# A change to a kernel

A Trainium2 kernel in raw Bass. Each change is traced through the code before it is run; then its result is given, and at the end why.

## The inputs

From the reference program:

~~~python
D_MODEL = 1024
BATCH = 1
SEQ = 1024
DEPTH = 1
CHUNK = 64
Q_BLOCK = 128
GMLP_BLOCK = 128
A_GROUPS = 4
A_GDIM = 64
A_WIDTH = A_GROUPS * A_GDIM
B_HEADS = 4
B_QK_DIM = 64
B_V_DIM = 2 * B_QK_DIM
B_WIDTH = B_HEADS * B_V_DIM
C_HEADS = 4
C_HEAD_DIM = 64
C_WIDTH = C_HEADS * C_HEAD_DIM
IDX_HEADS = 8
IDX_DIM = 32
TOPK_MAX = 256
MIX_WIDTH = A_WIDTH + B_WIDTH + C_WIDTH
FFN_HIDDEN = -(-8 * D_MODEL // (3 * 256)) * 256
OFF_A_U = 0
OFF_A_V = OFF_A_U + A_WIDTH
OFF_B_Q = OFF_A_V + A_WIDTH
OFF_B_K = OFF_B_Q + B_HEADS * 2 * B_QK_DIM
OFF_B_V = OFF_B_K + B_HEADS * 2 * B_QK_DIM
OFF_C_Q = OFF_B_V + B_WIDTH
OFF_C_K = OFF_C_Q + C_WIDTH
OFF_C_V = OFF_C_K + C_WIDTH
OFF_I_Q = OFF_C_V + C_WIDTH
OFF_I_K = OFF_I_Q + IDX_HEADS * IDX_DIM
OFF_I_W = OFF_I_K + IDX_DIM
IN_WIDTH = OFF_I_W + IDX_HEADS
DEEPNORM_ALPHA = (2 * DEPTH) ** 0.25
DEEPNORM_BETA = (8 * DEPTH) ** -0.25
LN_EPS = 1e-5
A_HEADS = 8
A_HEAD_DIM = D_MODEL // 16
A_WIDTH_2 = A_HEADS * A_HEAD_DIM
def setup_inputs(seed=0):
    out = dict(first_inputs(seed))
    for name, value in second_inputs(seed + 1).items():
        if name != "x":
            out[name + "_2"] = value
    return out
def setup_inputs(seed=0):
    import zlib
    import numpy as np
    out = dict(_drawn_inputs(seed))
    spreads = {}
    factors = {'gmlp_b_s': 3.56,
     'gmlp_ln_g': 7.953,
     'gmlp_ln_b': 29.178,
     'lam_q1': 57.376,
     'lam_k2': 98.488,
     'diff_subln_g': 3.348,
     'ln2_b': 2.683,
     'g_mix_post_2': 3.891,
     'g_ff_pre_2': 3.719,
     'g_ff_post_2': 4.078,
     'b_f_2': 64.0,
     'pool_scale_2': 3.222,
     'lam_k1': 5.859}
    for name, (base, spread) in spreads.items():
        noise = np.random.default_rng([zlib.crc32(name.encode()), seed]).standard_normal(out[name].shape)
        drawn = base * np.exp(spread * noise) if base else spread * noise
        out[name] = jnp.asarray(drawn.astype(out[name].dtype))
    for name, factor in factors.items():
        out[name] = (out[name] * factor).astype(out[name].dtype)
    return out
~~~

## The kernel

This version passes the check below. Parts that the changes do not touch are left out, as marked.

~~~python
from contextlib import ExitStack
import concourse.bass as bass
from concourse import mybir
F32 = mybir.dt.float32
F32R = mybir.dt.float32r
I32 = mybir.dt.int32
BF16 = mybir.dt.bfloat16
ALU = mybir.AluOpType
ACT = mybir.ActivationFunctionType
AX = mybir.AxisListType
P = 128
S = 1024
D = 1024
NB = S // P
KT = D // P
# ... lines 16 to 19 left out
NEG = -8e30
ALPHA = 2.0 ** 0.25
EPS_LN = 1e-5
# ... lines 23 to 27 left out
SLOPES = [2.0 ** (-2.0 * (h + 1)) for h in range(4)]
POOL_WINDOWS = (2, 4, 8, 16)
A_U, B_Q, B_V, C_Q, C_V, I_Q, I_K, I_W = 0, 512, 1536, 2048, 2560, 2816, 3072, 3104
V2, FL2, Z2, GL2 = 1024, 1536, 1544, 2568
N_ADA = 6 * D // P
RING, PARTS = 4, 3
HALF_PARTS = 2 * PARTS
SCORE_UNITS = [(b, h) for b in range(2, NB) for h in range(8)]
HALVES = (0, 1)
# ... lines 37 to 41 left out
def whole(n, dmas=1):
# ... lines 43 to 48 stand in the diff
    order = [(plain, j) for j in range(n_plain)]
    order += [(turns, i) for i in range(4, NB)]
# ... lines 51 to 56 stand in the diff
    "turn_x": ([], [None] * 4),
    "cqk": (whole(2), [0, 1]),
    "cv": (whole(4, 2), [None, None, None, 3]),
    "auv": (whole(4), [None, None, None, 3]),
# ... lines 61 to 68 stand in the diff
    "out1": (split(8), [None, None, None, 7]),
# ... lines 70 to 88 left out
    "down2": (down_steps(FFT // 2), []),
# ... lines 90 to 96 stand in the diff
    ORDER += [("sum1", half)] + [("down1", half * FT + k) for k in range(FT)]
# ... lines 98 to 110 left out
class Ledger:
    def __init__(self):
# ... lines 113 to 116 left out
        slot_free, half_free = [None] * RING, [None] * HALF_PARTS
        n_loads = n_parts = n_units = n_halves = 0
        for stage, i in ORDER:
# ... lines 120 to 126 stand in the diff
                n_loads += 1
                if kind == "seven":
                    slot_free[s] = ("low", stage, 7 * i + (5, 7)[c])
# ... lines 130 to 139 left out
                if kind:
                    assert n_halves % 2 == 0
                    self.part_before[stage, i, c] = half_free[2 * q:2 * q + 2]
# ... lines 143 to 149 stand in the diff
                    self.halves[stage, 7 * i + m] = (r, half_free[r])
                    half_free[r] = ("product", stage, 7 * i + m + 1)
                    n_halves += 1
# ... lines 153 to 160 left out
    def slot(self, stage, i, c):
        return self.chunks[stage, i, c][0]
    def loaded(self, stage, i, c):
        return self.chunks[stage, i, c][1]
    def slot_uses(self, stage, i, c):
        return self.chunks[stage, i, c][2]
    def part(self, stage, i, c):
        return self.chunks[stage, i, c][3]
    def part_uses(self, stage, i, c):
        return self.chunks[stage, i, c][4]
# ... lines 171 to 174 left out
    def pair(self, stage, i, u):
        return self.units[stage, i, u][0]
    def pair_uses(self, stage, i, u):
        return self.units[stage, i, u][1]
    def full(self, stage, i, u):
# ... lines 180 to 182 left out
        s, _, uses, q, part_uses, _, is_split = self.chunks[stage, i, chunk]
        return ("parts_used", q, part_uses + 1) if is_split else ("weights_used", s, uses + 1)
def program(nc, t, out):
    L = Ledger()
    with ExitStack() as ctx:
        def sem(name):
            return ctx.enter_context(nc.semaphore(name))
        KB = 256
        END = 186 * KB
        arena = ctx.enter_context(nc.sbuf_tensor("arena", [P, END], F32))
        arena_base = nc.sbuf_base - END * 4
        def view(kb, *dims):
            n = 1
            for d in dims:
                n *= d
            a = arena[:, int(kb * KB):int(kb * KB) + n]
            names = "abcd"[:len(dims)]
            if len(dims) > 1:
                a = a.rearrange(f"p ({' '.join(names)}) -> p {' '.join(names)}",
                                **{x: d for x, d in zip(names[1:], dims[1:])})
            return a
        def rounded(name, kb, *dims):
            return nc.alloc_sbuf_tensor_at(name, [P, *dims], F32R, offset=arena_base + kb * 1024)
        def alias(name, kb, *dims):
            return nc.alloc_sbuf_tensor_at(name, [P, *dims], F32, offset=arena_base + kb * 1024)
        def small(name, *shape):
            return ctx.enter_context(nc.sbuf_tensor(name, list(shape), F32))
        xT = view(0, KT, S)
        mix = view(0, NB, 512)
        oT = nc.alloc_sbuf_tensor_at("oT", [P, 2, S], F32, offset=arena_base + 16 * 1024)
        x_tok = view(32, NB, D)
        bqkT = view(32, 8, S)
        mixT_high, mixT_low = rounded("mixT_high", 32, KT, S), rounded("mixT_low", 120, KT, S)
# ... lines 216 to 223 left out
        score = {b: arena[:, score_off[b]:score_off[b] + P * (b + 1)] for b in range(2, NB)}
        bv = view(97, NB, 512)
        cvw = view(113, NB, 264)
        iqT = view(121.5, 2, S)
# ... lines 228 to 234 stand in the diff
        probT = view(158, 2, NB, P)
# ... lines 236 to 242 stand in the diff
        w_high, w_low = w_parts[:, :, 0, :], w_parts[:, :, 1, :]
# ... lines 244 to 259 left out
        fl, lsf_a, lsf_b = view(16, S), view(20, S), view(24, S)
# ... lines 261 to 295 left out
        ring = small("ring", P, 4, 1024)
        ident = small("ident", P, P)
        causal8 = small("causal8", P, P)
        wsT = small("wsT", P, 4, P)
        pool_w = small("pool_w", P, 2, P)
        misc = small("misc", P, 440)
        at = [0]
# ... lines 303 to 312 left out
        enough, ties = cut(6), cut(6)
        trial, reject = cut(6).bitcast(I32), cut(6).bitcast(I32)
        lam_s, lam_e, neglam = cut(2), cut(2), cut(1)
# ... lines 316 to 318 left out
        o_ssq = cut(32)
# ... lines 320 to 322 left out
        vstat = view(163.25, 3, 32)
# ... lines 324 to 326 left out
        PS = ctx.enter_context(nc.psum_tensor("PS", [P, 8, 512], F32))
        def pair(p):
            return PS[:, 2 * p:2 * p + 2, :]
# ... lines 330 to 339 left out
        weights_used = [sem(f"weights_used{s}") for s in range(RING)]
        parts_used = [sem(f"parts_used{q}") for q in range(PARTS)]
        weights_high = sem("weights_high")
        psum_full = [sem(f"psum_full{p}") for p in range(4)]
        psum_free = [sem(f"psum_free{p}") for p in range(4)]
# ... lines 345 to 349 left out
        consts_loaded = sem("consts_loaded")
# ... lines 351 to 366 stand in the diff
        xres_loaded = sem("xres_loaded")
# ... lines 368 to 385 left out
        xhat_made = [sem("xhat_made"), sem("xhat2_made")]
# ... lines 387 to 396 stand in the diff
        x3_made, out_made, out_stored = sem("x3_made"), sem("out_made"), sem("out_stored")
        class Sevens:
            def __init__(self, stage, g0, t0, p0, s0, n, x_high, x_low, t_high, t_low, temps, sums):
# ... lines 400 to 415 left out
            def part(self, n):
                q, e = divmod(L.half(self.stage, n), 2)
                return w_high[:, q, 512 * e:512 * e + 512], w_low[:, q, 512 * e:512 * e + 512]
# ... lines 419 to 572 left out
        class DownSevens:
# ... lines 574 to 599 left out
            def part(self, n):
                q, e = divmod(L.half(self.stage, n), 2)
                return w_high[:, q, 512 * e:512 * e + 512], w_low[:, q, 512 * e:512 * e + 512]
# ... lines 603 to 654 left out
            def add_hidden(self, dve, n):
# ... lines 656 to 662 left out
                if p == 2:
                    ins = dve.tensor_tensor(s, s, raw, ALU.add)
                elif p == 3:
                    ins = dve.tensor_tensor(s, s, raw, ALU.subtract)
                else:
                    ins = dve.tensor_tensor(raw if p == 4 else s, raw, s, ALU.subtract)
# ... lines 669 to 683 left out
            def add_weights(self, dve, n):
# ... lines 685 to 690 left out
                if p == 5:
                    ins = dve.tensor_tensor(raw, t, raw, ALU.subtract)
                elif p == 6:
                    ins = dve.tensor_tensor(t, t, raw, ALU.subtract)
                else:
                    ins = dve.tensor_tensor(t, raw, t, ALU.subtract)
# ... lines 697 to 793 left out
            def slot(self, u, m):
                return 2 * (u % 3) + m
# ... lines 796 to 964 left out
        def tok(b):
# ... lines 966 to 972 stand in the diff
# ... lines 973 to 997 left out
# ... lines 998 to 1005 stand in the diff
            g, half = divmod(u, 2)
            if u == 0:
                pe.wait_ge(pool_w_loaded, 64)
# ... lines 1009 to 1052 left out
        def weights_here(pe, stage, i, c):
            pe.wait_ge(weights_loaded[L.slot(stage, i, c)], L.loaded(stage, i, c))
        def split_here(pe, stage, i, c):
            pe.wait_ge(weights_used[L.slot(stage, i, c)], L.slot_uses(stage, i, c) + 1)
        def pair_here(pe, stage, i, u):
            if L.pair_uses(stage, i, u):
                pe.wait_ge(psum_free[L.pair(stage, i, u)], L.pair_uses(stage, i, u))
        def freed(eng, stage, i, u):
            eng.wait_ge(psum_free[L.pair(stage, i, u)], L.pair_uses(stage, i, u) + 1)
        def all_pairs_free(eng, stage, i=0):
# ... lines 1063 to 1065 left out
        def unit_here(eng, stage, i, u):
            kind, n, value = L.full(stage, i, u)
            eng.wait_ge({"weights_used": weights_used, "parts_used": parts_used, "psum_full": psum_full}[kind][n], value)
        def strip(of, b):
            return of[:, 2 * (b % 4):2 * (b % 4) + 2, 512 * (b // 4):512 * (b // 4) + 512]
        def half_of(h):
            return slice(512 * h, 512 * h + 512)
        def ada(pe, j):
# ... lines 1074 to 1084 left out
            mm.then_inc(weights_used[s], 1)
        def rows_out(act, g):
            last = 4 * g + 3
            act.wait_ge(weights_used[L.slot("ada", 0, last)], L.slot_uses("ada", 0, last) + 1)
            if g >= 1:
                act.wait_ge(ada_stored, 16 * g)
# ... lines 1091 to 1122 stand in the diff
                pair_here(pe, stage, 0, b)
                for k in range(tiles):
                    mm = pe.transpose(PS[:, 2 * p + k // 4, (k % 4) * P:(k % 4 + 1) * P], source(b, k), ident[:, :])
                mm.then_inc(psum_full[p], 1)
        def turn_tiles(pe, stage, i, source, apart=1):
# ... lines 1128 to 1134 left out
        def feature_tile(pe, stage, i, c, u, bank, h, x_high, x_low, tile_here=None, order=range(KT)):
# ... lines 1136 to 1146 left out
        def feature_tiles_split(pe, stage, i, h, x_high, x_low, tile_here=None):
# ... lines 1148 to 1155 left out
        def out_product(pe, stage, h, x_high, x_low, at, tile_here=None):
# ... lines 1157 to 1171 left out
        def _(pe):
# ... lines 1173 to 1220 left out
            for n, (b, h) in enumerate(SCORE_UNITS):
# ... lines 1222 to 1228 left out
                mm.then_inc(psum_full[p], 1)
                if n % 3 == 2:
                    for _ in range(1 if b < 5 else 2):
                        cqk_step(step)
# ... lines 1233 to 1248 stand in the diff
                p = L.pair("gmlp", 0, g // 2)
# ... lines 1250 to 1253 left out
                if g % 2 == 1:
                    mm.then_inc(psum_full[p], 1)
# ... lines 1256 to 1404 left out
        def _(act):
# ... lines 1406 to 1408 left out
            def link():
                act.wait_ge(act_chain, act_links[0])
            def copy_features(stage, i, dest, at=0):
                for c in range(len(STAGES[stage][0])):
                    p = L.pair(stage, i, c)
                    unit_here(act, stage, i, c)
                    act.copy(dest[:, at + c, :], flat(p)).then_inc(psum_free[p], 1)
            def copy_tiles(stage, h, u, dest):
                p = L.pair(stage, h, u)
                unit_here(act, stage, h, u)
                act.copy(dest[:, 2 * u:2 * u + 2, half_of(h)], pair(p)).then_inc(psum_free[p], 1)
# ... lines 1420 to 1466 left out
            def xhat_half(h):
                act.wait_ge(rms_rstd[0], h + 1)
                act.wait_ge(x2_stored, 16 * 4 * (h + 1))
                for b in range(4 * h, 4 * h + 4):
                    act.activation(y1[:, b, :], y1[:, b, :], ACT.Copy, scale=rstd[:, b:b + 1]).then_inc(xhat_made[0], 1)
            for b in range(NB):
                p = L.pair("turn_x", b // 4, b % 4)
                unit_here(act, "turn_x", b // 4, b % 4)
# ... lines 1475 to 1482 stand in the diff
                act.copy(iqT[:, c, :] if c < 2 else ikT[:, :], flat(p)).then_inc(psum_free[p], 1)
            for u in range(4):
                p = L.pair("cv", 0, u)
                unit_here(act, "cv", 0, u)
                act.copy(cvw[:, 2 * u:2 * u + 2, :], pair(p)[:, :, 0:264]).then_inc(psum_free[p], 1)
            def copy_cqk(i, c):
                p = L.pair("cqk", i, c)
                unit_here(act, "cqk", i, c)
                act.copy(cqkT[:, 2 * i + c, :], flat(p)).then_inc(psum_free[p], 1)
            for n, (b, h) in enumerate(SCORE_UNITS):
                p = L.pair("score", 0, n)
                unit_here(act, "score", 0, n)
                if n >= 2:
                    act.wait_ge(score_added, n - 1)
                act.activation(relu[:, n % 2, 0:P * (b + 1)], flat(p)[:, 0:P * (b + 1)], ACT.Relu
# ... lines 1498 to 1526 stand in the diff
            sparse.act(act)
# ... lines 1528 to 1705 left out
            for slot in range(2):
                act.wait_ge(hid_stored[slot], STORED2)
            for h in HALVES:
                for u in range(4):
                    copy_tiles("z2", h, u, z2T)
# ... lines 1711 to 1720 stand in the diff
            for r in (slice(0, 8), slice(64, 72)):
                act.copy(cum_r[r, :], fl[0:8, :]).then_inc(cum_high, 1)
# ... lines 1723 to 1725 left out
            def branch(i):
                act.wait_ge(merged_made, i + 1)
                act.copy(mergedT_high[:, i % KT, :], mergedT[:, i % KT, :]).then_inc(merged_high_made, 1)
# ... lines 1729 to 1892 left out
            for u in range(4):
# ... lines 1894 to 1899 left out
                act.activation(rstd[:, b:b + 1], rstd[:, b:b + 1], ACT.Sqrt, scale=1.0 / D).then_inc(rms_sqrt[3], 1)
        links = [0]
        @block.vector
        def _(dve):
            def link():
                links[0] += 1
                dve.wait_ge(dve_chain, links[0])
# ... lines 1907 to 1923 stand in the diff
                freed(dve, "cv", 0, u)
            do(dve.tensor_scalar(cvw[:, :, 256:264], cvw[:, :, 256:264], 1.0 / 16, None, ALU.mult))
            for n, (b, h) in enumerate(SCORE_UNITS):
# ... lines 1927 to 1929 left out
                if h == 0:
                    dve.tensor_scalar(score[b], relu[:, n % 2, 0:N], wcol, None, ALU.mult).then_inc(score_added, 1)
                else:
                    dve.wait_ge(score_added, n)
                    dve.scalar_tensor_tensor(out=score[b], in0=relu[:, n % 2, 0:N], scalar=wcol, in1=score[b],
                                             op0=ALU.mult, op1=ALU.add).then_inc(score_added, 1)
            dve.wait_ge(score_added, len(SCORE_UNITS))
            blocks = range(2, NB)
            for b in blocks:
                dve.memset(score[b][0:64, P * b + 64:P * b + P], FORBIDDEN).then_inc(topk_step, 1)
            steps = [len(blocks)]
            def stepped(ins):
# ... lines 1942 to 1955 stand in the diff
                count(g, ALU.is_ge, lambda n: 0.0)
            for bit in range(31, -1, -1):
# ... lines 1958 to 1963 stand in the diff
                    if bit == 31:
                        stepped(dve.tensor_scalar(trial[:, cols], reject[:, cols], 2 ** 30, None, ALU.bitwise_xor))
# ... lines 1966 to 1969 left out
# ... lines 1970 to 1975 stand in the diff
                rank = ranks[:, 0:N]
                T, left = guess(column[b]), ties[:, column[b]:column[b] + 1]
                stepped(dve.tensor_scalar(tested[b], score[b], T, None, ALU.is_equal))
                dve.wait_ge(topk_step, steps[0])
# ... lines 1980 to 1996 left out
            do(dve.tensor_scalar(vstat[:, 0, :], vstat[:, 0, :], 1.0 / 64, None, ALU.mult))
            do(dve.tensor_tensor(vg, vg, over(vstat[:, 0, :]), ALU.subtract))
# ... lines 1999 to 2006 stand in the diff
            dve.tensor_tensor(av, av, aln[:, 1:2, :].to_broadcast([P, NB, 256]), ALU.add).then_inc(v_normed, 1)
            for g in range(4):
# ... lines 2009 to 2012 left out
                ins = dve.scalar_tensor_tensor(out=ug, in0=PS[:, 2 * p + g % 2, :].rearrange("p (b c) -> p b c", c=64),
                                               scalar=bs_col[:, g:g + 1], in1=ug, op0=ALU.add, op1=ALU.mult)
# ... lines 2015 to 2022 stand in the diff
                for b in ((2 * u, 2 * u + 1) if u < 4 else ()):
                    do(dve.tensor_tensor(o_sq[:, 4 * (b % 4):4 * (b % 4) + 4, :], o_heads[b], o_heads[b], ALU.mult))
# ... lines 2025 to 2033 stand in the diff
# ... lines 2034 to 2284 left out
            for h in HALVES:
                p = L.pair("fl2", h, 0)
                unit_here(dve, "fl2", h, 0)
                dve.tensor_scalar(lsf_a[0:8, half_of(h)], PS[0:8, 2 * p, :], b_f[0:8, 0:1], None, ALU.add
                                  ).then_inc(psum_free[p], 1)
# ... lines 2290 to 2296 stand in the diff
            for g in range(2):
# ... lines 2298 to 2300 left out
                for tap in (1, 0):
                    back = 2 - tap
                    do(dve.scalar_tensor_tensor(out=y[:, back:S], in0=u[:, 0:S - back],
                                                scalar=conv_w[:, 2 * tap + g:2 * tap + g + 1], in1=y[:, back:S],
# ... lines 2305 to 2311 stand in the diff
            do(dve.tensor_tensor_scan(fl[0:8, :], lsf_b[0:8, :], lsf_a[0:8, :], 0.0, ALU.mult, ALU.add))
            dve.memset(cum_r[:, :].bitcast(F32), 0.0).then_inc(cum_done, 1)
# ... lines 2314 to 2479 left out
        def _(pool):
            def split_weight(stage, i, c):
                s, q = L.slot(stage, i, c), L.part(stage, i, c)
                pool.wait_ge(weights_loaded[s], L.loaded(stage, i, c))
                for before in L.part_before[stage, i, c]:
                    part_here(pool, before)
                pool.tensor_scalar(w_high[:, q, :], ring[:, s, :], 1.0, 1.0, ALU.mult, ALU.mult
                                   ).then_inc(weights_high, 1)
                pool.wait_ge(weights_high, L.splits_before(stage, i, c) + 1)
                pool.tensor_tensor(w_low[:, q, :], ring[:, s, :], w_high[:, q, :].bitcast(F32),
                                   ALU.subtract).then_inc(weights_used[s], 1)
# ... lines 2491 to 2500 left out
            def column(name, width=P):
                return t[name].rearrange("a (k p) -> p (a k)", p=width)
            links = [0]
            def do(ins):
                links[0] += 1
                ins.then_inc(pool_chain, 1)
                pool.wait_ge(pool_chain, links[0])
            do(pool.memset(ident[:, :], 0.0))
            pool.affine_select(out=ident[:, :], in_=ident[:, :], compare_op=ALU.not_equal, fill=1.0, base=0,
                               pattern=[[-1, P]], channel_multiplier=1).then_inc(ident_made, 1)
# ... lines 2511 to 2518 stand in the diff
            for dst, name in ((g_mix_pre, "g_mix_pre_2"), (g_ff_pre, "g_ff_pre_2"), (g_mix_post, "g_mix_post_2"),
# ... lines 2520 to 2529 left out
            assert loads == N_CONSTS
# ... lines 2531 to 2542 stand in the diff
                split_weight("out1", 0, k)
# ... lines 2544 to 2546 left out
            for g in range(2):
                pool.iota(pool_inv[:, g, :], pattern=[[1, 16]], base=1, channel_multiplier=0,
                          allow_small_or_imprecise_dtypes=True).then_inc(counts_made, 1)
# ... lines 2550 to 2597 left out
        def _(sp):
# ... lines 2599 to 2609 left out
            def feature_tile_load(stage, i, c, w, column):
                slot_free(stage, i, c)
                load(stage, i, c, ring[:, L.slot(stage, i, c), :].rearrange("p (k n) -> p k n", k=KT),
                     w.rearrange("(k p) n -> p k n", p=P)[:, :, column:column + P])
            def two_tile_load(stage, i, c, w, at):
                slot_free(stage, i, c)
                load(stage, i, c, ring[:, L.slot(stage, i, c), :].rearrange("p (k n) -> p k n", k=2),
                     w.rearrange("(k p) n -> p k n", p=P)[:, 2 * c:2 * c + 2, at:at + 512])
# ... lines 2618 to 2637 left out
            for i in range(2):
                for c in range(2):
# ... lines 2640 to 2650 stand in the diff
                for k in range(KT):
                    row_tile_load("out1", h, k, t["w_out"][0], k)
# ... lines 2653 to 2658 left out
            def hidden1(n):
                h, k = divmod(n, FT)
                at = h * PLAIN1 + k // 2 if k < 2 * PLAIN1 else k
# ... lines 2662 to 2748 left out
~~~

## The check

Each version is built for the chip and then run in the instruction-level simulator with its race detector on. The run must end, and the outputs must be finite and agree with the reference within bounds. A version can fail by a data race, a semaphore race, a deadlock, NaN or inf, wrong values, a read of memory that it has not written, or a refusal by the build. The simulator fills memory that was never written with NaN and refuses most reads of bytes that still belong to an earlier tile. The race detector takes semaphore waits and drains, with what follows from them, as order. Queue order serves between TensorE's matmuls and transposes, except in the row-tile case below; on another engine it does not order a compute instruction's write after an earlier compute instruction's read, whatever the distance. It also counts as data races, when nothing orders them, two engines on one PSUM bank and 32-partition quadrant, reads included; two matmuls from different row tiles of one tiling mode into one bank and quadrant; and two Pool instructions in which different Q7 cores both read or both write the same 16 partitions, the cores being counted from each operand's start partition. A wait on an engine's compute instruction covers its earlier compute instructions. Most reads of SBUF or PSUM bytes last written under another tensor's name are refused, padding included.

## Change 1, to the kernel above

~~~diff
--- before.py
+++ after.py
@@ -43,6 +43,8 @@
     return [(dmas, False)] * n
 def split(n):
     return [(1, True)] * n
+def alternate(n):
+    return [(1, "two")] * n
 def sevens(n):
     return [(1, "seven")] * n
 def ffn_order(plain, seven, turns, n_plain, n_seven):
@@ -51,6 +53,9 @@
     order += [(plain, n_plain + j) for j in range(n_plain)]
     return order + [(seven, g) for g in range(n_seven)]
 WEIGHT_SUMS, HIDDEN_SUMS, POOL_LOWS = (2, 3, 5, 6), (2, 3, 4, 5), (0, 1, 4)
+TOPK_GROUPS = ((7, 2, 3), (6, 5, 4))
+ACT_SUMS = (5, 6, 7)
+topk_column = {b: 3 * g + n for g, group in enumerate(TOPK_GROUPS) for n, b in enumerate(group)}
 def down_steps(n_k):
     return [(1, "down")] * (7 * n_k)
 STAGES = {
@@ -61,8 +66,8 @@
     "turn_ws": ([], [None]),
     "score": ([], [None] * len(SCORE_UNITS)),
     "gmlp": ([], [None, None]),
-    "bqk": (whole(4), [0, 1, 2, 3]),
-    "bv": (whole(4), [None, None, None, 3]),
+    "bqk": (alternate(8), [1, 3, 5, 7]),
+    "bv": (alternate(4), [None, 3]),
     "ada": (whole(N_ADA), []),
     "turn_mix": ([], [None] * NB),
     "turn_mod": ([], [None]),
@@ -90,7 +95,7 @@
     "end": ([], []),
 }
 ORDER = [("turn_x", 0), ("idx", 0), ("turn_x", 1), ("idx", 1), ("cv", 0), ("cqk", 0), ("score", 0), ("cqk", 1), ("auv", 0), ("turn_ws", 0),
-         ("bqk", 0), ("bqk", 1), ("bv", 0), ("gmlp", 0), ("ada", 0), ("turn_mix", 0), ("out1", 0), ("turn_mod", 0), ("out1", 1)]
+         ("bqk", 0), ("bv", 0), ("bqk", 1), ("bv", 1), ("gmlp", 0), ("ada", 0), ("turn_mix", 0), ("out1", 0), ("turn_mod", 0), ("out1", 1)]
 ORDER += [("turn_x1", b) for b in range(4)]
 ORDER += ffn_order("up1", "seven1", "turn_x1", PLAIN1, SEVENS1)
 for half in HALVES:
@@ -120,7 +125,7 @@
             chunks, units = STAGES[stage] if stage != "idx" else IDX[i]
             self.pairs_at[stage, i] = list(pairs)
             for c, (dmas, kind) in enumerate(chunks):
-                s, q = n_loads % RING, n_halves // 2 % PARTS
+                s, q = n_loads % RING, 1 + n_parts % 2 if kind == "two" else n_halves // 2 % PARTS
                 loads[s] += 16 * dmas
                 self.chunks[stage, i, c] = (s, loads[s], uses[s], q, parts[q], n_parts, kind)
                 self.slot_before[stage, i, c] = slot_free[s]
@@ -143,7 +148,7 @@
                     parts[q] += 1
                     half_free[2 * q:2 * q + 2] = [("part", q, parts[q])] * 2
                     n_parts += 1
-                    n_halves += 2
+                    n_halves += 0 if kind == "two" else 2
             if chunks and chunks[0][1] == "seven":
                 for m in range(7):
                     r = n_halves % HALF_PARTS
@@ -228,7 +233,9 @@
         ikT = view(129.5, S)
         ident16 = view(142, P // 2).bitcast(BF16)
         relu = view(133.5, 2, S)
-        ranks = view(165.5, S)
+        ranks = view(164, S)
+        bqkT_r, xT_r = rounded("bqkT_r", 32, KT, S), rounded("xT_r", 0, KT, S)
+        x_here = alias("x_here", 0, KT, S)
         tested_all = view(121.5, 2112).bitcast(BF16)
         tested = {b: tested_all[:, mask_at[b]:mask_at[b] + P * (b + 1)] for b in range(2, NB)}
         prob = [view(kb, S) for kb in (121.5, 125.5, 129.5, 133.5, 24, 28)]
@@ -236,7 +243,7 @@
         probT_c = view(32, 2, NB, 2 * P)
         ws_tok = view(159, 4, P)
         v_sq = view(121.5, NB * 4, 64)
-        dist = view(165.5, S)
+        dist, behind = view(164, S), view(158, P)
         bias8 = view(169.5, 4, S)
         o_sq = view(48, 16, P)
         w_parts = rounded("w_parts", 160, PARTS, 2, 1024)
@@ -351,16 +358,16 @@
         ws_loaded, ws_masked = sem("ws_loaded"), sem("ws_masked")
         ident_made = sem("ident_made")
         dist_made = sem("dist_made")
+        xin_high, xin_low = sem("xin_high"), sem("xin_low")
         bias_made = sem("bias_made")
-        lam_sums = sem("lam_sums")
-        lam_exps = sem("lam_exps")
+        lam_step = sem("lam_step")
         c_act_made = sem("c_act_made")
         ada_done = sem("ada_done")
         ada_rows, ada_stored = sem("ada_rows"), sem("ada_stored")
         v_normed = sem("v_normed")
-        norm_var = sem("norm_var")
-        norm_sqrt = sem("norm_sqrt")
+        norm_step = sem("norm_step")
         score_added = sem("score_added")
+        topk_masked, topk_summed = sem("topk_masked"), sem("topk_summed")
         topk_step, topk_done = sem("topk_step"), sem("topk_done")
         ident16_made = sem("ident16_made")
         mix_done = sem("mix_done")
@@ -387,10 +394,10 @@
         h_shifted = [sem("h_shifted"), sem("h2_shifted")]
         h_high_made = [sem("h_high_made"), sem("h2_high_made")]
         h_made = [sem("h_made"), sem("h2_made")]
-        fl_exp, fl_ln, cum_done = sem("fl_exp"), sem("fl_ln"), sem("cum_done")
+        fl_step, cum_done = sem("fl_step"), sem("cum_done")
         selw_made, counts_made = sem("selw_made"), sem("counts_made")
         cum_high, cum_split, causal_row_made = sem("cum_high"), sem("cum_split"), sem("causal_row_made")
-        pool_w_loaded, pool_w_zeroed = sem("pool_w_loaded"), sem("pool_w_zeroed")
+        pool_w_loaded = sem("pool_w_loaded")
         pooled, pool_mixed, br_bc_made = sem("pooled"), sem("pool_mixed"), sem("br_bc_made")
         merged_made, merged_high_made, merged_split = sem("merged_made"), sem("merged_high_made"), sem("merged_split")
         ones_made, diag_made = sem("ones_made"), sem("diag_made")
@@ -966,7 +973,7 @@
             return slice(b * P, (b + 1) * P)
         def b_bias(u, m):
             h, b = heads4[u]
-            return bias8[:, h, P * (NB - 1 - b):S], bias_made, 4
+            return bias8[:, h, P * (NB - 1 - b):S], bias_made, h + 1
         def c_bias(u, m):
             j, b = pairs2[u]
             return bias8[:, 2 * j + m, P * (NB - 1 - b):S], None, 0
@@ -998,8 +1005,8 @@
         def after_c(act, u):
             rows_c(act, u)
             if u == 4:
-                act.wait_ge(norm_var, 2)
-                act.activation(o_ssq[:, :], o_ssq[:, :], ACT.Sqrt).then_inc(norm_sqrt, 1)
+                act.wait_ge(norm_step, 3)
+                act.activation(o_ssq[:, :], o_ssq[:, :], ACT.Sqrt).then_inc(norm_step, 1)
         def pool_fill(pe, u):
             if u >= 4:
                 return
@@ -1091,32 +1098,59 @@
             act.copy(ada_row[:, g % 2, :], PS[:, 7, :]).then_inc(ada_rows, 1)
             act.wait_ge(ada_rows, g + 1)
             act.dma_start(ada_dram[:, 512 * g:512 * (g + 1)], ada_row[0:P:32, g % 2, :]).then_inc(ada_stored, 16)
-        def by_feature(pe, stage, i, source):
-            for c in range(len(STAGES[stage][0])):
-                s, p = L.slot(stage, i, c), L.pair(stage, i, c)
-                w = ring[:, s, :].rearrange("p (k n) -> p k n", k=KT)
-                weights_here(pe, stage, i, c)
-                pair_here(pe, stage, i, c)
-                for h in HALVES:
-                    for k in range(KT):
-                        mm = pe.matmul(PS[:, 2 * p + h, :], w[:, k, :], source[:, k, half_of(h)],
-                                       start=(k == 0), stop=(k == KT - 1))
-                mm.then_inc(weights_used[s], 1)
-        def by_token(pe, stage, source, width=512):
+        def by_token(pe, stage, source, width=512, by_tile=False):
             for c in range(4):
                 s = L.slot(stage, 0, c)
                 weights_here(pe, stage, 0, c)
+                steps = ([(k, b) for b in range(NB) for k in (2 * c, 2 * c + 1)] if by_tile and c == 3 else
+                         [(k, b) for k in (2 * c, 2 * c + 1) for b in range(NB)])
+                for k, b in steps:
+                    p = L.pair(stage, 0, b // 2)
+                    if k == 0 and b % 2 == 0:
+                        pair_here(pe, stage, 0, b // 2)
+                    mm = pe.matmul(PS[:, 2 * p + b % 2, 0:width], source[:, k, tok(b)],
+                                   ring[:, s, (k % 2) * width:(k % 2 + 1) * width],
+                                   start=(k == 0), stop=(k == KT - 1))
+                    if k == KT - 1 and b % 2 == 1 and b < NB - 1:
+                        mm.then_inc(psum_full[p], 1)
+                mm.then_inc(weights_used[s], 1)
+        def xin(h):
+            return (bqkT_r, xT_r)[h], xT_r
+        def in_features(pe, h):
+            x_high, x_low = xin(h)
+            for c in range(8):
+                p, q = L.pair("bqk", h, c // 2), L.part("bqk", h, c)
+                split_here(pe, "bqk", h, c)
+                if c % 2 == 0:
+                    pair_here(pe, "bqk", h, c // 2)
+                for k in range(KT):
+                    if c == 0:
+                        pe.wait_ge(xin_low, KT * h + k + 1)
+                    at = slice(k * P, (k + 1) * P)
+                    pe.matmul(PS[:, 2 * p + c % 2, :], w_high[:, q, at], x_high[:, k, half_of(1 - h)],
+                              start=(k == 0), stop=False)
+                    pe.matmul(PS[:, 2 * p + c % 2, :], w_high[:, q, at], x_low[:, k, half_of(h)], start=False, stop=False)
+                    mm = pe.matmul(PS[:, 2 * p + c % 2, :], w_low[:, q, at], x_high[:, k, half_of(1 - h)],
+                                   start=False, stop=(k == KT - 1))
+                mm.then_inc(parts_used[q], 1)
+        def in_tokens(pe, h):
+            x_high, x_low = xin(h)
+            for c in range(4):
+                q = L.part("bv", h, c)
+                split_here(pe, "bv", h, c)
                 for k in (2 * c, 2 * c + 1):
-                    for b in range(NB):
-                        p = L.pair(stage, 0, b // 2)
-                        if k == 0 and b % 2 == 0:
-                            pair_here(pe, stage, 0, b // 2)
-                        mm = pe.matmul(PS[:, 2 * p + b % 2, 0:width], source[:, k, tok(b)],
-                                       ring[:, s, (k % 2) * width:(k % 2 + 1) * width],
-                                       start=(k == 0), stop=(k == KT - 1))
-                        if k == KT - 1 and b % 2 == 1 and b < NB - 1:
+                    at = slice((k % 2) * 512, (k % 2 + 1) * 512)
+                    for n in range(4):
+                        p = L.pair("bv", h, n // 2)
+                        if k == 0 and n % 2 == 0:
+                            pair_here(pe, "bv", h, n // 2)
+                        high, low = x_high[:, k, tok(4 * (1 - h) + n)], x_low[:, k, tok(4 * h + n)]
+                        pe.matmul(PS[:, 2 * p + n % 2, :], high, w_high[:, q, at], start=(k == 0), stop=False)
+                        pe.matmul(PS[:, 2 * p + n % 2, :], high, w_low[:, q, at], start=False, stop=False)
+                        mm = pe.matmul(PS[:, 2 * p + n % 2, :], low, w_high[:, q, at], start=False, stop=(k == KT - 1))
+                        if k == KT - 1 and n == 1:
                             mm.then_inc(psum_full[p], 1)
-                mm.then_inc(weights_used[s], 1)
+                mm.then_inc(parts_used[q], 1)
         def turn_blocks(pe, stage, source, tiles):
             for b in range(NB):
                 p = L.pair(stage, 0, b)
@@ -1233,16 +1267,16 @@
                         step += 1
             for r in range(step, 64):
                 cqk_step(r)
-            by_token(pe, "auv", xT)
+            by_token(pe, "auv", xT, by_tile=True)
             pe.wait_ge(ws_masked, 1)
             p = L.pair("turn_ws", 0, 0)
             pair_here(pe, "turn_ws", 0, 0)
             for g in range(4):
                 mm = pe.transpose(PS[:, 2 * p, g * P:(g + 1) * P], ws_tok[:, g, :], ident[:, :])
             mm.then_inc(psum_full[p], 1)
-            by_feature(pe, "bqk", 0, xT)
-            by_feature(pe, "bqk", 1, xT)
-            by_token(pe, "bv", xT)
+            for h in HALVES:
+                in_features(pe, h)
+                in_tokens(pe, h)
             freed(pe, "turn_ws", 0, 0)
             pe.wait_ge(v_normed, 1)
             for g in range(4):
@@ -1475,8 +1509,8 @@
                 act.copy(xT[:, :, tok(b)], flat(p).rearrange("p (k n) -> p k n", k=KT)).then_inc(psum_free[p], 1)
             act.wait_ge(consts_loaded, 16 * N_CONSTS)
             act.activation(c_act[:, :], c_col[:, :], ACT.Silu).then_inc(c_act_made, 1)
-            act.wait_ge(lam_sums, 2)
-            act.activation(lam_e[:, :], lam_s[:, :], ACT.Exp).then_inc(lam_exps, 1)
+            act.wait_ge(lam_step, 2)
+            act.activation(lam_e[:, :], lam_s[:, :], ACT.Exp).then_inc(lam_step, 1)
             for c in range(3):
                 p = L.pair("idx", c // 2, c % 2)
                 unit_here(act, "idx", c // 2, c % 2)
@@ -1498,29 +1532,69 @@
                                ).then_inc(psum_free[p], 1)
                 if n == 38:
                     copy_cqk(0, 0)
-            copy_cqk(0, 1)
-            for c in range(2):
-                copy_cqk(1, c)
-            act.wait_ge(score_added, len(SCORE_UNITS))
-            for u in range(4):
+            summed = [0]
+            def sum_masks():
+                for b in (b for group in TOPK_GROUPS for b in group if b in ACT_SUMS):
+                    summed[0] += 1
+                    act.wait_ge(topk_masked, summed[0])
+                    act.activation(tested[b], tested[b], ACT.Square, accum_out=enough[:, topk_column[b]:topk_column[b] + 1]
+                                   ).then_inc(topk_summed, 1)
+            def copy_auv(u):
                 p = L.pair("auv", 0, u)
                 unit_here(act, "auv", 0, u)
                 chained(act.activation(au[:, 2 * u:2 * u + 2, :], pair(p)[:, :, 0:256], ACT.Gelu_apprx_tanh))
                 act.activation(av[:, 2 * u:2 * u + 2, :], pair(p)[:, :, 256:512], ACT.Gelu_apprx_tanh
                                ).then_inc(psum_free[p], 1)
-            link()
-            p = L.pair("turn_ws", 0, 0)
-            unit_here(act, "turn_ws", 0, 0)
-            act.copy(wsT[:, :, :].rearrange("p g n -> p (g n)"), PS[:, 2 * p, :]).then_inc(psum_free[p], 1)
-            copy_features("bqk", 0, bqkT)
-            copy_features("bqk", 1, bqkT, 4)
-            act.wait_ge(norm_var, 1)
-            act.activation(vstat[:, 1, :], vstat[:, 1, :], ACT.Sqrt).then_inc(norm_sqrt, 1)
+            def copy_ws():
+                link()
+                p = L.pair("turn_ws", 0, 0)
+                unit_here(act, "turn_ws", 0, 0)
+                act.copy(wsT[:, :, :].rearrange("p g n -> p (g n)"), PS[:, 2 * p, :]).then_inc(psum_free[p], 1)
+            def copy_bv(h, u):
+                p = L.pair("bv", h, u)
+                unit_here(act, "bv", h, u)
+                act.copy(bv[:, 4 * h + 2 * u:4 * h + 2 * u + 2, :], pair(p)).then_inc(psum_free[p], 1)
+            def high_in(h, k):
+                if h == 1 and k % 2 == 0:
+                    q = L.part("bv", 0, k // 2)
+                    act.wait_ge(parts_used[q], L.part_uses("bv", 0, k // 2) + 1)
+                act.copy(xin(h)[0][:, k, half_of(1 - h)], xT[:, k, half_of(h)]).then_inc(xin_high, 1)
+            def beside_bit(i):
+                if i == 0:
+                    copy_cqk(0, 1)
+                if i == 2:
+                    copy_cqk(1, 0)
+                if i == 5:
+                    copy_cqk(1, 1)
+                    act.wait_ge(score_added, len(SCORE_UNITS))
+                if 6 <= i < 14:
+                    high_in(0, i - 6)
+                if 14 <= i < 18:
+                    copy_auv(i - 14)
+                if i == 17:
+                    copy_ws()
+                if i in (18, 20, 23, 25):
+                    copy_tiles("bqk", 0, (18, 20, 23, 25).index(i), bqkT)
+                if 25 <= i < 29:
+                    high_in(1, 2 * (i - 25))
+                    high_in(1, 2 * (i - 25) + 1)
+                if i == 28:
+                    copy_bv(0, 0)
+                    copy_bv(0, 1)
+            sum_masks()
+            for i in range(32):
+                sum_masks()
+                beside_bit(i)
             for u in range(4):
-                p = L.pair("bv", 0, u)
-                unit_here(act, "bv", 0, u)
-                act.copy(bv[:, 2 * u:2 * u + 2, :], pair(p)).then_inc(psum_free[p], 1)
-            act.wait_ge(bias_made, 4)
+                copy_tiles("bqk", 1, u, bqkT)
+            act.wait_ge(norm_step, 1)
+            act.activation(vstat[:, 1, :], vstat[:, 1, :], ACT.Sqrt).then_inc(norm_step, 1)
+            for u in range(2):
+                copy_bv(1, u)
+            act.wait_ge(dist_made, 5)
+            for h in range(4):
+                act.activation(bias8[:, h, :], dist, ACT.Copy, scale=-8.0 * SLOPES[h]).then_inc(dist_made, 1)
+            act.wait_ge(dist_made, 5 + 4)
             act.wait_ge(c_act_made, 1)
             act.copy(c_wide, c_act[:, :].unsqueeze(2).to_broadcast([P, KT, 32])).then_inc(c_act_made, 1)
             diff.act(act)
@@ -1711,10 +1785,10 @@
             for u in range(4):
                 copy_tiles("qk2", 0, u, qk2T)
             copy_tiles("qk2", 1, 0, qk2T)
-            act.wait_ge(fl_exp, 1)
+            act.wait_ge(fl_step, 1)
             chained(act.activation(lsf_b[0:8, :], lsf_b[0:8, :], ACT.Exp, scale=-1.0))
             link()
-            act.activation(lsf_b[0:8, :], lsf_b[0:8, :], ACT.Ln, bias=1.0).then_inc(fl_ln, 1)
+            act.activation(lsf_b[0:8, :], lsf_b[0:8, :], ACT.Ln, bias=1.0).then_inc(fl_step, 1)
             for u in range(1, 4):
                 copy_tiles("qk2", 1, u, qk2T)
             act.wait_ge(cum_done, 1)
@@ -1907,17 +1981,12 @@
             def do(ins):
                 ins.then_inc(dve_chain, 1)
                 link()
-            dve.wait_ge(dist_made, 1)
-            do(dve.scalar_tensor_tensor(out=dist, in0=dist, scalar=-1.0, in1=dist, op0=ALU.mult, op1=ALU.max))
-            for h in range(4):
-                do(dve.tensor_scalar(bias8[:, h, :], dist, -8.0 * SLOPES[h], None, ALU.mult))
-                dve.memset(bias8[0:64, h, S - 64:S], NEG).then_inc(bias_made, 1)
             dve.wait_ge(consts_loaded, 16 * N_CONSTS)
             for j in range(2):
                 dve.tensor_tensor_reduce(out=vstat_lam[:, j, :], in0=lam_v[:, 2 * j, :], in1=lam_v[:, 2 * j + 1, :],
                                          scale=1.0, scalar=0.0, op0=ALU.mult, op1=ALU.add,
-                                         accum_out=lam_s[:, j:j + 1]).then_inc(lam_sums, 1)
-            dve.wait_ge(lam_exps, 1)
+                                         accum_out=lam_s[:, j:j + 1]).then_inc(lam_step, 1)
+            dve.wait_ge(lam_step, 3)
             do(dve.tensor_tensor(neglam[:, :], lam_e[:, 1:2], lam_e[:, 0:1], ALU.subtract))
             do(dve.tensor_scalar(neglam[:, :], neglam[:, :], -LAM_INIT, None, ALU.add))
             for u in range(4):
@@ -1942,14 +2011,17 @@
                 ins.then_inc(topk_step, 1)
                 steps[0] += 1
             dve.wait_ge(topk_step, steps[0])
-            groups = ((2, 3, 7), (4, 5, 6))
-            counted = {}
-            column = {b: 3 * g + n for g, group in enumerate(groups) for n, b in enumerate(group)}
+            groups, column = TOPK_GROUPS, topk_column
+            counted, masked, masks = {}, {}, [0]
             def count(g, op, threshold):
                 for b in groups[g]:
-                    stepped(dve.tensor_scalar(tested[b], score[b], threshold(column[b]), None, op, ALU.add,
-                                              accum_out=enough[:, column[b]:column[b] + 1]))
-                counted[g] = steps[0]
+                    if b in ACT_SUMS:
+                        dve.tensor_scalar(tested[b], score[b], threshold(column[b]), None, op).then_inc(topk_masked, 1)
+                        masks[0] += 1
+                    else:
+                        stepped(dve.tensor_scalar(tested[b], score[b], threshold(column[b]), None, op, ALU.add,
+                                                  accum_out=enough[:, column[b]:column[b] + 1]))
+                counted[g], masked[g] = steps[0], masks[0]
             def guess(n):
                 return trial[:, n:n + 1].bitcast(F32)
             for g in range(2):
@@ -1958,6 +2030,7 @@
                 for g in range(2):
                     cols = slice(3 * g, 3 * g + 3)
                     dve.wait_ge(topk_step, counted[g])
+                    dve.wait_ge(topk_summed, masked[g])
                     stepped(dve.tensor_scalar(reject[:, cols], enough[:, cols], float(TOPK),
                                               -1.0 if bit == 31 else float(2 ** bit), ALU.is_lt, ALU.mult))
                     dve.wait_ge(topk_step, steps[0])
@@ -1970,6 +2043,7 @@
                     dve.wait_ge(topk_step, steps[0])
                     count(g, ALU.is_ge if bit else ALU.is_gt, guess)
             dve.wait_ge(topk_step, steps[0])
+            dve.wait_ge(topk_summed, masks[0])
             stepped(dve.tensor_scalar(ties[:, :], enough[:, :], -1.0, float(TOPK), ALU.mult, ALU.add))
             for n, b in enumerate(blocks):
                 N = P * (b + 1)
@@ -1999,8 +2073,8 @@
             do(dve.tensor_tensor(v_sq, vg, vg, ALU.mult))
             do(dve.tensor_reduce(vstat[:, 1, :], v_sq, AX.X, ALU.add))
             dve.tensor_scalar(vstat[:, 1, :], vstat[:, 1, :], 1.0 / 64, EPS_LN, ALU.mult, ALU.add
-                              ).then_inc(norm_var, 1)
-            dve.wait_ge(norm_sqrt, 1)
+                              ).then_inc(norm_step, 1)
+            dve.wait_ge(norm_step, 2)
             do(dve.reciprocal(vstat[:, 2, :], vstat[:, 1, :]))
             do(dve.tensor_tensor(vg, vg, over(vstat[:, 2, :]), ALU.mult))
             do(dve.tensor_tensor(av, av, aln[:, 0:1, :].to_broadcast([P, NB, 256]), ALU.mult))
@@ -2015,8 +2089,9 @@
                 ins.then_inc(psum_free[p] if g % 2 else dve_chain, 1)
                 if g % 2 == 0:
                     link()
-            for u in range(4):
-                freed(dve, "bv", 0, u)
+            for h in HALVES:
+                for u in range(2):
+                    freed(dve, "bv", h, u)
             diff.dve(dve, link)
             o_heads = [mix[:, b, 0:512].rearrange("p (h e) -> p h e", e=P) for b in range(NB)]
             def normalise_heads(u):
@@ -2025,9 +2100,9 @@
                 if u in (1, 3):
                     do(dve.tensor_reduce(o_ssq[:, 8 * u - 8:8 * u + 8], o_sq[:, 0:16, :], AX.X, ALU.add))
                 if u == 3:
-                    dve.tensor_scalar(o_ssq[:, :], o_ssq[:, :], 1.0 / P, EPS_LN, ALU.mult, ALU.add).then_inc(norm_var, 1)
+                    dve.tensor_scalar(o_ssq[:, :], o_ssq[:, :], 1.0 / P, EPS_LN, ALU.mult, ALU.add).then_inc(norm_step, 1)
                 if u == 5:
-                    dve.wait_ge(norm_sqrt, 2)
+                    dve.wait_ge(norm_step, 4)
                     do(dve.reciprocal(o_ssq[:, :], o_ssq[:, :]))
                     do(dve.tensor_scalar(o_ssq[:, :], o_ssq[:, :], 1.0 - LAM_INIT, None, ALU.mult))
                 if 6 <= u < 6 + NB:
@@ -2290,7 +2365,7 @@
                 freed(dve, "fl2", h, 0)
             dve.wait_ge(selw_made, 5)
             dve.scalar_tensor_tensor(out=lsf_b[0:8, :], in0=lsf_a[0:8, :], scalar=-1.0, in1=lsf_a[0:8, :],
-                                     op0=ALU.mult, op1=ALU.max).then_inc(fl_exp, 1)
+                                     op0=ALU.mult, op1=ALU.max).then_inc(fl_step, 1)
             for h in HALVES:
                 for u in range(4):
                     freed(dve, "z2", h, u)
@@ -2305,7 +2380,7 @@
                                                 op0=ALU.mult, op1=ALU.add))
                 do(dve.tensor_tensor(z2T[:, 4 + g, :], y, z2T[:, 4 + g, :], ALU.mult))
                 dve.sem_inc(br_bc_made, 1)
-            dve.wait_ge(fl_ln, 1)
+            dve.wait_ge(fl_step, 2)
             do(dve.scalar_tensor_tensor(out=lsf_a[0:8, :], in0=lsf_a[0:8, :], scalar=0.0, in1=lsf_b[0:8, :],
                                         op0=ALU.min, op1=ALU.subtract))
             do(dve.memset(lsf_b[0:8, :], 1.0))
@@ -2511,8 +2586,6 @@
             do(pool.memset(causal8[:, :], 0.0))
             pool.affine_select(out=causal8[:, :], in_=causal8[:, :], compare_op=ALU.is_ge, fill=NEG, base=0,
                                pattern=[[-1, P]], channel_multiplier=1).then_inc(ident_made, 1)
-            pool.iota(dist, pattern=[[-1, S]], base=S - P, channel_multiplier=1,
-                      allow_small_or_imprecise_dtypes=True).then_inc(dist_made, 1)
             pool.wait_ge(x_loaded[NB - 1], 16)
             load(c_col[:, :], column("c_2"))
             load(b_ada[:, :], column("b_ada_2"))
@@ -2531,12 +2604,55 @@
             pool.dma_start(ws_tok, t["gmlp_w_s"].rearrange("a g t s -> t (a g) s")).then_inc(ws_loaded, 16)
             pool.wait_ge(ws_loaded, 16)
             pool.memset(ws_tok[0:64, :, 64:128], 0.0).then_inc(ws_masked, 1)
-            pool.memset(pool_w[:, :, :], 0.0).then_inc(pool_w_zeroed, 1)
-            pool.wait_ge(pool_w_zeroed, 1)
+            do(pool.memset(pool_w[:, :, :], 0.0))
             for g in range(4):
                 r = slice(64 * (g % 2), 64 * (g % 2) + 64)
                 pool.dma_start(pool_w[r, g // 2, r], t["w_pool_2"][0, g]).then_inc(pool_w_loaded, 16)
+            def low_in(h, k):
+                pool.wait_ge(xin_high, KT * h + k + 1)
+                pool.tensor_tensor(xT_r[:, k, half_of(h)], x_here[:, k, half_of(h)],
+                                   xin(h)[0][:, k, half_of(1 - h)].bitcast(F32), ALU.subtract).then_inc(xin_low, 1)
+            for c in range(2):
+                split_weight("bqk", 0, c)
+            for k in range(KT):
+                if k % 2 == 0 and k < 6:
+                    s = L.slot("auv", 0, k // 2)
+                    pool.wait_ge(weights_used[s], L.slot_uses("auv", 0, k // 2) + 1)
+                if k == 6:
+                    unit_here(pool, "auv", 0, 1)
+                low_in(0, k)
+            for c in range(2, 8):
+                split_weight("bqk", 0, c)
+            for c in range(3):
+                split_weight("bv", 0, c)
+            low_in(1, 0)
+            low_in(1, 1)
+            split_weight("bv", 0, 3)
+            low_in(1, 2)
+            low_in(1, 3)
+            split_weight("bqk", 1, 0)
+            low_in(1, 4)
+            low_in(1, 5)
+            split_weight("bqk", 1, 1)
+            low_in(1, 6)
+            low_in(1, 7)
+            for c in range(2, 8):
+                split_weight("bqk", 1, c)
+            for c in range(4):
+                split_weight("bv", 1, c)
             pool.wait_ge(topk_done, NB - 2)
+            pool.iota(dist, pattern=[[-1, S]], base=S - P, channel_multiplier=1,
+                      allow_small_or_imprecise_dtypes=True).then_inc(dist_made, 1)
+            pool.iota(behind, pattern=[[1, P]], base=0, channel_multiplier=-1,
+                      allow_small_or_imprecise_dtypes=True).then_inc(dist_made, 1)
+            pool.wait_ge(dist_made, 2)
+            for part in (dist[:, S - P:S], behind):
+                pool.tensor_scalar(part, part, 0.0, None, ALU.max).then_inc(dist_made, 1)
+            pool.wait_ge(dist_made, 4)
+            pool.tensor_tensor(dist[:, S - P:S], dist[:, S - P:S], behind, ALU.add).then_inc(dist_made, 1)
+            for h in range(4):
+                pool.wait_ge(dist_made, 5 + h + 1)
+                pool.memset(bias8[0:64, h, S - 64:S], NEG).then_inc(bias_made, 1)
             pool.tensor_copy(ident16, ident[:, :]).then_inc(ident16_made, 1)
             pool.wait_ge(sparse.out_stored, sparse.n_out)
             for k in range(2):
@@ -2640,11 +2756,11 @@
                     feature_tile_load("cqk", i, c, w1, C_Q + (2 * i + c) * P)
             for c in range(4):
                 two_tile_load("auv", 0, c, w1, A_U)
-            for i in range(2):
+            for h in HALVES:
+                for c in range(8):
+                    feature_tile_load("bqk", h, c, w1, B_Q + c * P)
                 for c in range(4):
-                    feature_tile_load("bqk", i, c, w1, B_Q + i * 512 + c * P)
-            for c in range(4):
-                two_tile_load("bv", 0, c, w1, B_V)
+                    two_tile_load("bv", h, c, w1, B_V)
             for j in range(N_ADA):
                 feature_tile_load("ada", 0, j, t["w_ada_2"][0], j * P)
             for h in HALVES:
~~~

### Trace

1. The diff in order, without judgement.
 - `alternate` adds kind "two". `TOPK_GROUPS`, `ACT_SUMS` and `topk_column` are new.
 - `bqk` becomes 8 split chunks and `bv` 4, each run per half. A "two" chunk takes `q = 1 + n_parts % 2` and leaves `n_halves` alone.
 - `ranks` and `dist` move to 164 KiB and `behind` is at 158. `bqkT_r` (32), `xT_r` (0) and `x_here` (0) are new names.
 - Semaphores merge into `lam_step`, `norm_step` and `fl_step`. New ones are `xin_high`, `xin_low`, `topk_masked` and `topk_summed`.
 - PE: `by_tile`, `in_features`, `in_tokens`. ACT: mask sums, `beside_bit`, bias scaling. DVE: bias removed, masks handed to ACT. Pool: `low_in`, splits, dist, bias memsets. SP: load order.

2. Merged semaphores. `lam_step`: DVE gives 2, ACT waits 2 and gives 3, DVE waits 3. `norm_step`: DVE 1, ACT 2, DVE 3 (u == 3), ACT 4, each waited on before the next increment. `fl_step`: DVE 1, ACT 2. Every value has one producer.

3. Ledger. Before `bqk`, n_parts = 0 and n_halves = 0. The chunks take q = 1, 2, 1, 2, and so on; 24 chunks end on q = 2. `out1` then starts at n_halves = 0, q = 0, and finds `half_free` for q 1 and 2 set to their last "part" counts. The assertion `n_halves % 2 == 0` holds. `L.full` sees a truthy kind and returns `parts_used`, which `in_features` and `in_tokens` increment once per chunk. The `bv` list `[None, 3]` matches `psum_full` at `n == 1`, k = 7, then chunk 3.

4. Space. `w_parts` gives 8 KiB per q: q1 is 168–176 and q2 is 176–184. `ranks` and `dist` cover 164–168, so only q0 overlaps them, and "two" never uses q0. `bias8` (169.5–185.5) overlaps q1 and q2. ACT writes it after `copy_bv(1, 1)`, whose `unit_here` waits for PE's last bv chunk, so the parts have been read. `vstat` ends at 163.625. Lines placing other views near 164 are left out.

5. Top-k masks. Group 0 masks block 7; group 1 masks 6 and 5. After the first counts `masked` is {0: 1, 1: 3}. `sum_masks` runs 1 + 32 = 33 times, three sums each, giving 99. DVE counts 33 times, also 99. Can DVE rewrite `tested[7]` or `trial` while either is in use? `dve.wait_ge(topk_summed, masked[g])` stands before the reject, and ACT reached that value only after `topk_masked`, so both the mask op and its sum are complete. Columns 7→0, 2→1, 3→2, 6→3, 5→4, 4→5 fit `slice(3 * g, 3 * g + 3)`. Squares of 0 and 1 sum to the count. `ties` waits for 99.

6. Input halves, h = 0. ACT writes high to `bqkT_r[:, k, 512:1024]`; Pool writes low to `xT_r[:, k, 0:512]`. Does auv still need those xT bytes? k = 0, 2 and 4 wait for auv chunks 0, 1 and 2. k = 6 waits for auv unit 1; with `by_tile`, chunk 3 goes b by b, and unit 1 is signalled at b = 3, k = 7, so blocks 0 to 3 have been read. `copy_tiles("bqk", 0, ...)` writes columns 0:512 of `bqkT`, clear of the high half.

7. h = 1. High goes to `xT_r[:, k, 0:512]` over the old low values, after `parts_used` for bv chunk k // 2. Low goes to columns 512:1024, after `xin_high` 9 to 16, which follow PE's auv reads through ACT's wait. `copy_tiles("bqk", 1, 0)` overwrites the high half of h = 0 only after PE's bqk(1) chunk 1, later than bv(0). All three are ordered.

8. Is there a cycle? At i = 25 ACT waits for bv(0) chunk 0. PE needs bqk(0) pairs 0 and 1 free, done at i = 18 and 20. Pool's `low_in(1, 0)` and `low_in(1, 1)` need only that chunk, then it splits bv(0, 3). `low_in(1, 6)` needs ACT at i = 28, after chunk 3, whose split is already issued. bqk(1) unit 2 needs `copy_bv(0, 0)`, at i = 28. ACT's mask waits depend only on DVE, which waits only for ACT's sums. The chain advances.

9. Bias. Pool gives `dist_made` 1 and 2, then 3 and 4, then 5. ACT waits 5 and gives 6 to 9; Pool waits 6 to 9 before each memset. The last 128 columns hold max(p − j, 0) + max(j − p, 0), the absolute distance; earlier columns are already positive. `b_bias` waits for `bias_made` h + 1, one increment per head in Pool order. Whether `topk_done` follows the last read of `ranks` lies in omitted lines.

10. Names of the new reads. PE reads `w_high`, `w_low`, `bqkT_r` and `xT_r`, each written under that name. Pool's in1 is `xin(h)[0]`, again written under its own name by ACT. ACT's `high_in` reads `xT`, the arena view that it wrote.

11. Who writes `x_here`? It is `alias("x_here", 0, KT, S)`, made by `nc.alloc_sbuf_tensor_at` as a tensor of its own. `low_in` reads `x_here[:, k, half_of(h)]`. For h = 0, k = 0 that is bytes 0–2047 from the arena's base. Their last writer is `act.copy(xT[:, :, tok(b)], ...)`, and `xT = view(0, KT, S)` is a slice of `arena`. The name is new, so all its uses are in the diff: one allocation and this read, no write. Does `xT_r` cover it? No: it is another name, and it is written to those bytes only by this same instruction. The check refuses most reads of bytes last written under another tensor's name.

12. Could ordering or a skip avoid it? `low_in(0, 0)` runs unconditionally after `xin_high` 1 and auv chunk 0, on every schedule. Synchronisation is sound there; only ownership of the bytes is wrong. The Trainium skill does not say how such an alias is tracked; the statement of the check decides.

13. Ranking. Waits, counts, parts and values close. The one fault is certain and early: Pool's first `low_in` reads arena bytes through the never-written name `x_here`. The forecast is a refused read of data that belongs to another tensor, before any wrong value could form.

Verdict before the run: it reads memory that it has not written, or goes out of bounds (chance of passing: 29 in 100).

### Result

The version read memory that it had not written, or went out of bounds.

~~~text
RuntimeError: Attempt to read data for sbuf tensor x_here_54 (id: 12) accessed memory that's potentially conflicting with
  - arena (line 197, 
~~~

## Trying a fix

Step 11 found it. `x_here_54` (id 12) is the refused read in `low_in`; the cut message names `arena`, line 197, as the conflicting owner. The read must use the writer's name: `xT`, as `high_in` does. No other printed read needs `x_here`, so its alias goes.

~~~diff
--- before.py
+++ after.py
@@ -236,5 +236,4 @@
         ranks = view(164, S)
         bqkT_r, xT_r = rounded("bqkT_r", 32, KT, S), rounded("xT_r", 0, KT, S)
-        x_here = alias("x_here", 0, KT, S)
         tested_all = view(121.5, 2112).bitcast(BF16)
         tested = {b: tested_all[:, mask_at[b]:mask_at[b] + P * (b + 1)] for b in range(2, NB)}
@@ -2611,5 +2610,5 @@
             def low_in(h, k):
                 pool.wait_ge(xin_high, KT * h + k + 1)
-                pool.tensor_tensor(xT_r[:, k, half_of(h)], x_here[:, k, half_of(h)],
+                pool.tensor_tensor(xT_r[:, k, half_of(h)], xT[:, k, half_of(h)],
                                    xin(h)[0][:, k, half_of(1 - h)].bitcast(F32), ALU.subtract).then_inc(xin_low, 1)
             for c in range(2):
~~~

Each `low_in` reads a half still last written through `arena`: for h = 1 the earlier `xT_r` writes stay in columns 0:512. Address, dtype, waits and counts are unchanged, and no space is added. The remaining risk is a fault that the early refusal hid, likely in a left-out view near 158 or 164 KiB, or in the new chain of waits. The printed waits close, so a pass is more likely. Chance of passing: 82 in 100.

The patched version was refused by the build.

~~~text
DOES NOT COMPILE: (TensorTensor: I-22520)Source Kernel "kernel:"File "kernel.py",line 2612 [INTERNAL_ERROR] [NCC_IBIR228] State buffer allocation failed: total size of tensors that need to be allocated in state buffer to execute I-22520 exceeds state buffer per-partition capacity.
Total accessed bytes per partition: 256008
Tensor details:
arena: 190464 Bytes per Partition and total of: 24379392 Bytes in SB
bqkT_r_52: 32768 Bytes per Partition and total of: 4194304 Bytes in SB
xT_r_53: 32768 Bytes per Partition and total of: 4194304 Bytes in SB
SB partition size: 229376
[cut]
~~~

### A second try, on top of the first

The first try named the ownership fault rightly, but its patch fell short: it ran into a build limit that `x_here` had avoided. NCC_IBIR228 sums whole tensors that one instruction touches, here the `low_in` subtraction at line 2612. `arena` is 190464 bytes per partition and `bqkT_r_52` and `xT_r_53` are 32768 each, which makes 256000; the message gives 256008 against 229376 and does not list the other 8. Its tail is cut. With h = 1 only `arena` and `xT_r` meet, 223232, which fits. A repair needs a small tensor that also owns the bytes. Aliasing only the read fails on ownership; reading `arena` fails on size. So `xT` itself must become the small alias, from the `turn_x` copy onwards, for all its readers.

~~~diff
--- before.py
+++ after.py
@@ -213,5 +213,5 @@
         def small(name, *shape):
             return ctx.enter_context(nc.sbuf_tensor(name, list(shape), F32))
-        xT = view(0, KT, S)
+        xT = alias("xT", 0, KT, S)[:, :, :]
         mix = view(0, NB, 512)
         oT = nc.alloc_sbuf_tensor_at("oT", [P, 2, S], F32, offset=arena_base + 16 * 1024)
~~~

The `turn_x` copy, the projections, `high_in` and `low_in` now share one name, so ownership agrees. The h = 0 subtraction touches three tensors of 32768, or 98304 bytes, under 229376. The address and every wait stay. The risk is a left-out line that reads these bytes through `arena` before rewriting them, or a race or wait fault not yet reached because neither earlier version ran that far. The printed uses agree, so a pass remains likely. Chance of passing: 80 in 100.

The patched version passed the check.

The run confirms one name for writer and readers, and a size that the build accepts. It shows no chip behaviour, as the patched version was not run on a chip. Instructions, addresses and waits match the failing version, so the patch only satisfies the check and gives up nothing. "A repair needs a small tensor that also owns the bytes" and "So `xT` itself must become the small alias" are too strong: by the limit's sum, keeping `arena` and cutting `bqkT_r` into small tensors per `k` would also fit. The second try rested on left-out lines: that none of them reads these bytes through `arena` before rewriting them was a guess until the run.

## Why change 1 failed

The deciding rule is the stated check's: most reads of bytes last written under another tensor's name are refused, and `low_in`'s read was one of them. Before the change the printed readers of the input in these bytes used `xT`, the view of `arena` through which they were written.

The first try showed a second rule. The build sums the whole size of each tensor that one instruction touches, however small the slice, and refuses a sum above the capacity of a partition. Overlapping tensors are counted in full. The version before the change had no subtraction over `bqkT_r` and `xT_r`, so it never met that sum. A repair needs both: the name that wrote the bytes, and tensors small enough together. Making `xT` the alias supplies both and changes no value read.

By the code a chip would read the same fp32 words at the same address through either name, so the first refusal is the checker's alone.

The trace in hindsight. The forecast was right, and by the real cause. Step 11 decided it. One side remark of step 11 is false: it says that `xT_r` is written to those bytes only by `low_in(0, 0)`, but ACT's `high_in(1, 0)` later writes `xT_r[:, 0, 0:512]` too, as step 7 says. That write comes after the refused read, so the forecast stands.

Recounted and holding: 33 rounds of three sums give 99; parts at 168–176 and 176–184 KiB; `xin_high` 9 to 16 for the second half.

Step 12's "Synchronisation is sound there" and step 3's n_parts = 0 rest partly on left-out lines. Step 10 did not ask what orders ACT's `high_in` read after ACT's own `xT` copies; the patched version adds no wait there and passed. No step summed the tensors that one instruction touches, the limit that the first try met. The patched version keeps the mask, part, bias and cycle logic of steps 2 to 9 unchanged, so its pass clears those for the check.

To carry over. When a change adds a second `alloc_sbuf_tensor_at` name over live bytes and reads through it, find the last writer of those bytes and check that it wrote under that same name; matching address, dtype and waits do not satisfy this check. Before swapping one name for another, add up the full sizes of all tensors that the instruction touches.
